# A change to a kernel

A Trainium2 kernel in Tile. Each change is traced through the code before it is run; then its result is given, and at the end why.

## The inputs

From the reference program:

~~~python
D_MODEL = 1024
BATCH = 1
SEQ = 1024
DEPTH = 2
MEM_LEN = 256
N_MIXERS = 3
HEAD_DIM = 64
N_MIX_HEADS = 12
MIX_WIDTH = N_MIX_HEADS * HEAD_DIM
N_MEM_HEADS = 4
MEM_WIDTH = N_MEM_HEADS * HEAD_DIM
OUT_WIDTH = MIX_WIDTH + MEM_WIDTH
Q_BLOCK = 128
MLA_Q_RANK = 256
MLA_KV_RANK = 128
MLA_NOPE_DIM = 64
MLA_ROPE_DIM = 32
MLA_QK_DIM = MLA_NOPE_DIM + MLA_ROPE_DIM
MLA_V_DIM = 64
ROPE_THETA = 10000.0
MOBA_BLOCK = 256
MOBA_TOPK = 3
D_FF = 2816
CONV_WIDTH = 3
EPS = 1e-6
POS_OFFSET_MAX = 1024
FOX_IN = 3 * MIX_WIDTH + N_MIX_HEADS + MEM_WIDTH
MLA_IN = MLA_Q_RANK + MLA_KV_RANK + MLA_ROPE_DIM + MEM_WIDTH
MOBA_IN = 3 * MIX_WIDTH + MEM_WIDTH
kernel_name = 'hybrid_fox_mla_moba_memxattn_convffn'
~~~

The reference program's inputs, by name, type and shape:

~~~text
x: float32 [1, 1024, 1024]
mem: float32 [1, 256, 1024]
positions: int32 [1, 1024]
norm_mix: float32 [2, 1024]
norm_ffn: float32 [2, 1024]
w_out: float32 [2, 1024, 1024]
mem_norm: float32 [1024]
w_mem_kv: float32 [1024, 512]
mem_q_gain: float32 [2, 64]
mem_k_gain: float32 [2, 64]
fox_w_in: float32 [1, 1024, 2572]
fox_b_f: float32 [1, 12]
fox_q_gain: float32 [1, 64]
fox_k_gain: float32 [1, 64]
mla_w_in: float32 [1, 1024, 672]
mla_qa_norm: float32 [1, 256]
mla_kva_norm: float32 [1, 128]
mla_w_q_up: float32 [1, 256, 1152]
mla_w_kv_up: float32 [1, 128, 1536]
mla_q_gain: float32 [1, 96]
mla_k_gain: float32 [1, 96]
moba_w_in: float32 [0, 1024, 2560]
moba_q_gain: float32 [0, 64]
moba_k_gain: float32 [0, 64]
ffn_w_up: float32 [2, 1024, 5632]
ffn_conv_w: float32 [2, 3, 5632]
ffn_conv_b: float32 [2, 5632]
ffn_w_down: float32 [2, 2816, 1024]
~~~

## The kernel

This version passes the check below. Parts that the changes do not touch are left out, as marked.

~~~python
from contextlib import ExitStack, nullcontext
import concourse.bass as bass
import concourse.tile as tile
from concourse import mybir
from concourse._compat import with_exitstack
F32 = mybir.dt.float32
F32R = mybir.dt.float32r
BF16 = mybir.dt.bfloat16
I32 = mybir.dt.int32
AF = mybir.ActivationFunctionType
OP = mybir.AluOpType
AX = mybir.AxisListType.X
# ... lines 13 to 62 left out
def hybrid_kernel(ctx: ExitStack, tc: tile.TileContext, A, out):
# ... lines 64 to 94 left out
    psum = ctx.enter_context(tc.tile_pool(name="psum", bufs=2, space=PSUM))
    def psS():
        return psum.tile([P, 1024], F32, name="psS", tag="S", bufs=2)
    def psO():
        return psum.tile([P, 512], F32, name="psO", tag="O", bufs=1)
    def psX():
        return psum.tile([P, 512], F32, name="psX", tag="X", bufs=3)
    ps_turn = [0]
    def psB():
        ps_turn[0] = (ps_turn[0] + 1) % 4
        return psX() if ps_turn[0] else psO()
# ... lines 106 to 159 left out
    def gains():
# ... lines 161 to 164 left out
        px = psX()
        transpose(px[:, 0:16], rows, ident[:16, :16])
        nc.vector.tensor_copy(g_cols, px[:, 0:16])
# ... lines 168 to 184 left out
    def sumsq(acc, src, n):
        junk = small.tile([P, 1024], BF16, name="junk", bufs=1)
        nc.scalar.activation(junk[:, :n], src, AF.Square, accum_out=acc)
# ... lines 188 to 211 left out
    def slot(name="slot", dt=F32):
        return pl.slots.tile([P, 1024], dt, name=name, tag="slot")
# ... lines 214 to 223 left out
    def attention(heads, leads, offset=0, bg=None, fill={}):
        def maxpass(h):
            mA = small.tile([P, 12], F32, name="mA")
            def chunk(segs, n, col):
                px = psX()
                width = segs[0][2]
                for qt, k0, nk, off, mc, mw in segs:
                    mm(px[:, off:off + nk], h.max_q(qt), h.max_k(k0, nk), True, True)
                    if mw:
                        mm(px[:, off + mc:off + mc + mw], idb, mQ[:, :mw], False, True)
                nc.vector.tensor_reduce(mA[:, col:col + n],
                                        px[:, :n * width].rearrange("p (a b) -> p a b", a=n), axis=AX, op=OP.max)
            def final():
                if len(h.max_chunks) > 4:
                    nc.vector.tensor_tensor(mA[:, 4:8], mA[:, 4:8], mA[:, 8:12], op=OP.max)
                px = psX()
                transpose(px[:8, :P], mA[:, 0:8], ident)
                row = small.tile([8, P], F32R, name="mrow")
                nc.vector.tensor_scalar(row, px[:8, :P], -1.0, None, op0=OP.mult)
# ... lines 243 to 273 left out
        def av_units(h, g, ph, plo):
            half, parts = h.groups[g]
            def hi(i):
                if i == 0 and (g == 0 or h.groups[g - 1][0] != half):
                    h.o[half] = psO()
# ... lines 279 to 293 left out
        def evacuate(h, half):
# ... lines 295 to 300 left out
            if half == 1:
                r, b = divmod(h.row, 2)
                nc.sync.dma_start(pl.sum[r][8 * b:8 * b + 8, :], h.oh[64:65, :])
                if b:
                    nc.sync.dma_start(pl.OT[r][64:128, :], h.oh[0:64, :])
                    later.append([LATER[0], lambda: norm1(r)])
                    later.append([LATER[1], lambda: norm2(r, 0)])
                    later.append([LATER[2], lambda: norm2(r, 1)])
# ... lines 309 to 317 left out
        def norm2(r, half):
            raw = pl.OT[r]
            hs = slice(half * 512, half * 512 + 512)
            px = psX()
            mm(px, sel4, pl.rows[r][:, hs], True, True)
            mul("v", raw[:, hs], raw[:, hs], px)
# ... lines 324 to 327 left out
        later, pend, los = [], [], []
        with tc.high_priority(offset=offset):
# ... lines 330 to 335 left out
        def tick():
            for a in list(later):
                a[0] -= 1
                if a[0] <= 0:
                    later.remove(a)
# ... lines 341 to 390 left out
        while len(later) > 3:
            tick()
        pin[0] = False
        return [a[1] for a in sorted(later, key=lambda a: a[0])]
# ... lines 395 to 408 left out
    def load_T(src, Th, Tl, tl0, tl1, gcol, n, half):
        px = psX()
        for i in range(4):
            transpose(px[:n, i * P:(i + 1) * P], src(half * 4 + i), ident)
        hs = slice(half * 512, half * 512 + 512)
        nc.scalar.activation(Th[0:n, hs], px[:n, :], AF.Identity, scale=gcol)
        nc.vector.scalar_tensor_tensor(Tl[tl0:tl1, hs], px[:n, :], gcol, Th[0:n, hs].bitcast(F32),
# ... lines 416 to 454 left out
    class MemHead(Head):
# ... lines 456 to 461 left out
        def prep(self):
# ... lines 463 to 475 left out
            def kt():
                g = gc(f"mem_k{self.L}", HD)
                px = psX()
                for t in range(2):
                    transpose(px[:64, t * P:(t + 1) * P], kmem[:, t, h * HD:(h + 1) * HD], ident)
                nc.scalar.activation(KA[0:64, :MEM], px[:64, :256], AF.Identity, scale=g)
                nc.vector.scalar_tensor_tensor(KB[64:128, :MEM], px[:64, :256], g, KA[0:64, :MEM].bitcast(F32),
# ... lines 483 to 527 left out
    def out_proj(L, load_x, after, rest, raws, new_w):
        for half in range(2):
# ... lines 530 to 544 left out
            def add(t, pb):
                nc.vector.tensor_tensor(X[t][:, hs], X[t][:, hs], pb, op=OP.add)
                if half == 1:
                    after(t)
# ... lines 549 to 562 left out
                    for i, (l, r) in enumerate(terms(order[-1:], t)):
                        mm(pbs[t], l, r, False, i == 2)
                    add(t, pbs[t])
                t0 = 4
            for t in range(t0, NT):
                pb = psB()
                mm3(pb, terms(order, t))
                add(t, pb)
    class FFN:
        PRODUCTS = {1: ("A11", "B11", "a"), 6: ("S2", "T2", "b"), 2: ("A12", "B21", "a"), 7: ("S3", "T3", "b"),
                    5: ("S1", "T1", "c"), 4: ("A22", "T4", "d"), 3: ("S4", "B22", "c")}
        FIRST = (1, 2, 6, 7, 4, 5, 3)
        ORDER = (1, 4, 6, 5, 7, 2, 3)
        LOOK = 5
        def __init__(self, L, side):
            self.L, self.side, self.other = L, side, "left" if side == "right" else "right"
            self.rp, self.fc = open_pool("f_raw", 3, side=side), open_pool("f_const", 1, side=side)
            self.cw = self.fc.tile([P, 4, 2 * NCH], F32, name="cw")
            self.raws, self.ops, self.sums, self.GW = {}, {}, {}, {}
            for c, j in ((0, 1), (0, 0), (1, 1)):
                self.load_up(c, j)
            self.x47, self.t1, self.t2, self.x03, self.hx = (open_pool(n, 1, side=side)
                                                             for n in ("x47", "f_T1", "f_T2", "x03", "f_gain"))
            for t in range(NT):
                X[t] = (self.x03 if t < 4 else self.x47).tile([P, D], F32, name=f"x{t}")
            self.T1, self.T2 = (p.tile([P, 4, 512], F32, name="f_T") for p in (self.t1, self.t2))
            self.gain = self.hx.tile([P, D], F32, name="f_gain")
            row_bcast(self.gain, A["norm_ffn"][L], D)
            self.norm = Norm(lambda t: X[t], self.gain)
        def ready(self, t):
            self.norm.stats(t)
            nc.sync.dma_start(xr_d[t * P:(t + 1) * P, :], X[t])
            self.norm.scale(t, X[t])
            if t >= 4:
                u = t - 4
                b12, b22 = X[t][:, 0:512], X[t][:, 512:1024]
                sub("v", self.T1[:, u], b12, X[u][:, 0:512])
                sub("v", self.T2[:, u], b22, self.T1[:, u])
                sub("p", b12, b22, b12)
        def load_up(self, c, j):
            raw = self.rp.tile([P, ND, P], F32, name="f_raw")
            col = j * DFF + c * P
            nc.sync.dma_start(raw, A["ffn_w_up"][self.L][:, col:col + P].rearrange("(c p) j -> p c j", p=P))
            self.raws[c, j] = raw
        def blocks(self, c):
            A1, A2 = (self.raws[c, j] for j in range(2))
            return {"A11": A1[:, 0:4], "A12": A1[:, 4:8], "A21": A2[:, 0:4], "A22": A2[:, 4:8]}
        def make_sums(self, c, *names):
            b = self.blocks(c)
            s = self.sums.setdefault(c, {})
            for n in names:
                s[n] = self.sp.tile([P, 4, P], F32, name=f"f_{n}")
            for n in names:
                if n == "S1":
                    nc.vector.tensor_tensor(s[n], b["A21"], b["A22"], op=OP.add)
                elif n == "S2":
                    sub("v", s[n], s["S1"], b["A11"])
                elif n == "S3":
                    sub("p", s[n], b["A11"], b["A21"])
                else:
                    sub("p", s[n], b["A12"], s["S2"])
        def make_op(self, c, k, le="p"):
            n = self.PRODUCTS[k][0]
            src = self.sums[c][n] if n[0] == "S" else self.blocks(c)[n]
            op = self.op.tile([P, 2, 4, P], F32R, name="f_op")
            split(op[:, 0], op[:, 1], src, "a", le)
            self.ops[c, k] = op
        def taps(self):
            L = self.L
            raw = self.cr.tile([P, S], F32, name="f_cv")[0:2 * NCH, 0:512].rearrange("p (a b) -> p a b", a=4)
            nc.scalar.dma_start(raw[:, 0:3, :], A["ffn_conv_w"][L].rearrange("k (c j) -> c k j", j=P))
            nc.scalar.dma_start(raw[:, 3, :], A["ffn_conv_b"][L].rearrange("(c j) -> c j", j=P))
            px = psB()
            for k in range(4):
                transpose(px[:, k * 44:(k + 1) * 44], raw[:, k, :], ident[:44, :44])
            copy("v", self.cw, px[:, :176].rearrange("p (a b) -> p a b", a=4))
        def block(self, name):
            src = {"B11": lambda t: X[t][:, 0:512], "B21": lambda t: X[t][:, 512:1024],
                   "T3": lambda t: X[t + 4][:, 0:512], "B22": lambda t: X[t + 4][:, 512:1024],
                   "T1": lambda t: self.T1[:, t], "T2": lambda t: self.T2[:, t], "T4": lambda t: self.T2[:, t]}[name]
# ... lines 643 to 649 stand in the diff
                px = px.rearrange("p (d i) -> p d i", d=4)
# ... lines 651 to 656 stand in the diff
                    self.acc[acc] = psB()
                else:
# ... lines 659 to 665 stand in the diff
            self.begun.add(acc)
# ... lines 667 to 672 stand in the diff
            def add(o, x, y):
                nc.vector.tensor_tensor(o, x, y, op=OP.add)
            if k == 1:
                self.p1 = self.pu.tile([P, 512], F32, name="f_p1")
                copy("a", self.p1, acc["a"])
            elif k == 6:
                self.u2 = self.pu.tile([P, 512], F32, name="f_u2", bufs=1)
                add(self.u2, acc["b"], self.p1)
            elif k == 2:
                self.cg = self.cr.tile([P, S], F32, name="f_cg")
                copy("a", self.cg[:, head], acc["a"])
            elif k == 7:
                self.u3 = self.pu.tile([P, 512], F32, name="f_u3", bufs=1)
                add(self.u3, acc["b"], self.p1)
                self.cv = self.cr.tile([P, S], F32, name="f_cv")
            elif k == 3:
                add(self.cg[:, tail], acc["c"], self.u2)
            self.done.add(k)
            for need, o, x in (({7, 5}, tail, "c"), ({7, 4}, head, "d")):
                if k in need and self.done >= need:
                    add(self.cv[:, o], acc[x], self.u3)
            if k in (4, 5, 7) and self.done >= {4, 5, 7}:
                self.val = self.conv(c, 1, self.cv)
            if k == 3:
                gate = self.conv(c, 0, self.cg)
                mul("v", self.val, gate, self.val)
                self.g[c] = self.val
                self.acc, self.begun, self.done = {}, set(), set()
        def conv(self, c, j, src):
            ch, cw = j * NCH + c, self.cw
            v = self.cvp.tile([P, S], F32, name="f_v")
            nc.scalar.activation(v, src, AF.Identity, bias=cw[:, 3, ch:ch + 1], scale=cw[:, 2, ch:ch + 1])
            for k in (1, 2):
                nc.vector.scalar_tensor_tensor(v[:, k:], src[:, :S - k], cw[:, 2 - k, ch:ch + 1], v[:, k:],
                                               op0=OP.mult, op1=OP.add)
            if j == 0:
                nc.scalar.activation(v, v, AF.Silu)
            return v
        def store(self, c):
            nc.sync.dma_start(g_d[c * P:(c + 1) * P, :], self.g.pop(c))
        def look(self, n):
            if n >= len(self.seq):
                return
            c, k = self.seq[n]
            i = n - 7 * c
            if i == (0 if c else 2):
                self.make_sums(c, "S1", "S2")
            self.make_op(c, k)
            if i == 2:
                self.make_sums(c, "S3", "S4")
            if i == (3 if c else 4) and c + 1 < NCH:
                self.load_up(c + 1, 0)
            if i == 5 and c + 2 < NCH:
                self.load_up(c + 2, 1)
        def run(self, finish):
            self.hx.release()
            self.op, self.sp, self.pu, self.cr = (open_pool(n, b, side=self.other) for n, b in
                                                  (("f_op", 6), ("f_S", 1), ("f_pu", 2), ("f_cr", 1)))
            self.B, self.g, self.pools = {}, {}, []
            self.acc, self.begun, self.done = {}, set(), set()
            self.seq = [(c, k) for c in range(NCH) for k in (self.ORDER if c else self.FIRST)]
# ... lines 734 to 766 stand in the diff
                    self.load_down(0, 0, 0)
                    self.load_down(0, 1, 0)
                if n == len(self.seq) - 4:
                    p_end = tc.cur_priority
                    self.dlook(0)
                if n == len(self.seq) - 3:
                    self.dlook(1)
            for p in self.pools[::-1]:
                p.release()
            self.even, self.odd, self.op2 = (open_pool(n, b, side=self.other) for n, b in
                                             (("f_even", 1), ("f_odd", 1), ("f_op2", 4)))
            self.slots = [[pool.tile([P, S], F32, name=f"f_d{i}") for i in range(8)] for pool in (self.even, self.odd)]
            if self.side == "left":
                self.slots = [s[::-1] for s in self.slots]
            xp = open_pool("f_x", 1, side=self.side)
            for t in range(NT) if self.side == "right" else range(NT - 1, -1, -1):
                X[t] = xp.tile([P, D], F32, name=f"f_x{t}")
            urgent = lambda: tc.high_priority(offset=tc.cur_priority - p_end)
            with urgent():
                for n in range(2, len(self.blocks_of[0])):
                    dma = self.load_down(0, n, 0)
                with tc.issue_after(dma.ins):
                    for n in range(len(self.blocks_of[0])):
                        self.load_down(0, n, 1)
                    for t in range(NT):
                        dma = nc.sync.dma_start(X[t], xr_d[t * P:(t + 1) * P, :])
                self.dlook(2)
            self.behind(*self.seq[-1])
            with tc.issue_after(dma.ins):
                self.store(NCH - 1)
            self.slots[0] += [self.cr.tile([P, S], F32, name=n) for n in ("f_cv", "f_cg")]
            for n, (s, k, i) in enumerate(self.dseq):
                if (s, k, i) == (len(self.blocks_of) - 1, 3, 0):
                    self.p_tail = tc.cur_priority
                self.down(s, k, i, finish)
                if n:
                    with urgent() if n < 4 else nullcontext():
                        self.dlook(n + 2)
            pin[0] = False
            for p in (self.op2, self.odd, self.even, self.cr, self.pu, self.sp, self.op):
                p.release()
            self.xp = xp
        def close(self):
            for p in (self.xp, self.cvp, self.rp2, self.fc, self.rp):
                p.release()
        DOWN = {1: ("A11", "B11", 0, True, (0, 0)), 5: ("S1", "T1", 1, True, (1, 1)), 6: ("S2", "T2", 0, False, (0, 1)),
                3: ("S4", "B22", 1, False, (0, 1)), 7: ("S3", "T3", 0, False, (1, 1)), 2: ("A12", "B21", 1, True, (0, 0)),
                4: ("A22", "T4", 0, False, (1, 0))}
        BLOCKS = (4, 4, 3)
        TURN = (((None, None, None, None, 0, 1, 2, 3), (4, 5, 6, 7, 8, 9, 0, 1), (4, 5, 6, 7, 8, 9)),
                (range(8), range(8), range(2, 8)))
        DS = ((("S1", "p1a"), ("S2", "p1b"), ("S3", "u3"), ("S4", "u2")),) * 2 + ((("S1", "p1a"), ("S2", "u3"), ("S3", "S4")),)
        def plan_down(self):
            self.blocks_of, c = [], 0
            for n in self.BLOCKS:
                self.blocks_of.append([c + 2 * i for i in range(n)])
                c += 2 * n
            self.dseq = [(s, k, i) for s, cs in enumerate(self.blocks_of) for k in self.DOWN for i in range(len(cs))]
            self.dops, self.dT, self.D, self.dtiles = {}, {}, {}, {}
        def sum_tile(self, n):
            if n not in self.dtiles:
                self.dtiles[n] = (self.sp.tile([P, 4, P], F32, name="f_" + n).rearrange("p a b -> p (a b)") if n[0] == "S"
                                  else self.pu.tile([P, 512], F32, name="f_" + n[:2], bufs=2 if n[0] == "p" else 1))
            return self.dtiles[n]
        def load_down(self, s, i, odd):
            if s >= len(self.blocks_of) or not 0 <= i < len(self.blocks_of[s]):
                return
            c = self.blocks_of[s][i] + odd
            for j, src in enumerate((g_d, A["ffn_w_down"][self.L])):
                if c == 0 or c == 2:
                    pool = self.rp2 if c and j else self.rp
                    raw = pool.tile([P, ND, P], F32, name="f_raw").rearrange("p a b -> p (a b)")
                else:
                    raw = self.slots[odd][self.TURN[odd][s][2 * i + j]]
                dma = nc.sync.dma_start(raw, src[c * P:(c + 1) * P, :])
                self.D[s, i, odd, j] = raw
            return dma
        def operand(self, s, i, name, j):
            h0, h1 = slice(0, 512), slice(512, 1024)
            e, o = (self.D.get((s, i, odd, j)) for odd in range(2))
            if name in ("A11", "B11"):
                return e[:, h0]
            if name in ("A21", "B12", "S3", "T3"):
                return e[:, h1]
            if name in ("A12", "B21"):
                return o[:, h0]
            if name in ("A22", "B22"):
                return o[:, h1]
            return self.dT[s, i, j]
        def down_sums(self, s, k, i):
            g, w = ({n: self.operand(s, i, n, j) for n in names} if k != 1 else None
                    for j, names in enumerate((("A11", "A12", "A21", "A22"), ("B11", "B12", "B21", "B22"))))
# ... lines 859 to 862 left out
            if k == 5:
                nc.vector.tensor_tensor(S_, g["A21"], g["A22"], op=OP.add)
                sub("v", T_, w["B12"], w["B11"])
            elif k == 6:
                sub("v", S_, S_, g["A11"])
                sub("v", T_, w["B22"], T_)
            elif k == 3:
                sub("v", S_, g["A12"], S_)
            elif k == 7:
                sub("v", g["A21"], g["A11"], g["A21"])
                sub("v", w["B12"], w["B22"], w["B12"])
            elif k == 2:
                sub("v", T_, w["B21"], T_)
# ... lines 876 to 880 left out
                hl = (self.op if n < 6 or n % 5 < 3 else self.op2).tile([P, 2, 4, P], F32R, name="f_op").rearrange(
                    "p a b c -> p a (b c)")
# ... lines 883 to 894 left out
        def down(self, s, k, i, finish):
# ... lines 896 to 898 left out
            if k == 1 and i == 0:
                two = [psS(), psS()]
                sets = [[t[:, a * 512:a * 512 + 512] for t in two for a in range(2)], [psB() for a in range(4)]]
# ... lines 902 to 920 left out
    pl.slots = slots = open_pool("slots", 18)
# ... lines 922 to 929 left out
    def load_w(c, after=lambda d: None):
        W = []
        n = 256 if c == 6 else 396 if c == 0 else 384
        for d in range(ND):
            after(d)
# ... lines 935 to 955 left out
    def project(W, t):
        n = W[0][0].shape[1]
        pb = psB()
# ... lines 959 to 1074 left out
    def mem_q_norm(ssm, tiles, t0=0, n=NT, eng="pp"):
# ... lines 1076 to 1106 left out
    for p in (wp, wr, hp):
        p.release()
# ... lines 1109 to 1127 left out
    for p in (pl.p, pl.pf, vp, qkp, l0):
        p.release()
# ... lines 1130 to 1136 left out
    wp.release()
    raws.release()
    slots.release()
# ... lines 1140 to 1153 left out
        return tc.high_priority(offset=max(tc.cur_priority - p, 0))
# ... lines 1155 to 1165 left out
            raw = ffn.rp.tile([P, ND, P], F32, name="f_raw").rearrange("p a b -> p (a b)")[:, :N1 + N2]
# ... lines 1167 to 1179 left out
    pl.slots = slots = open_pool("slots1", 9, side="right")
# ... lines 1181 to 1220 left out
    class Group:
# ... lines 1222 to 1239 left out
        def project(self, u):
            wh, wl = self.w[:, 0], self.w[:, 1]
            t2 = slice(2 * u, 2 * u + 2)
            pq, pk = psX(), psX()
# ... lines 1244 to 1249 left out
            copy("a", self.q[:, t2].rearrange("p t h d -> p (t h d)"), pq[:, :384])
# ... lines 1251 to 1255 left out
            copy("a", self.k[:, t2, :, 0:64], kv[:, :, :, 0:64])
            copy("a", self.vh[:, t2, :, 0:64], kv[:, :, :, 64:128])
            sub("v", self.vl[:, t2], kv[:, :, :, 64:128], self.vh[:, t2, :, 0:64].bitcast(F32))
# ... lines 1259 to 1300 left out
    def project1(t, a, n):
        pb = psB()
# ... lines 1303 to 1311 left out
    def latents_T(t0):
        px = psS()
        for c, g in enumerate(("qa0", "qa1", "kva")):
            pc = px[:, c * 256:(c + 1) * 256]
            for i in range(2):
                transpose(pc[:, i * P:(i + 1) * P], lat[t0 + i][:, c * P:(c + 1) * P], ident)
        for c, g in enumerate(("qa0", "qa1", "kva")):
            pc = px[:, c * 256:(c + 1) * 256]
# ... lines 1320 to 1358 left out
    def swap():
# ... lines 1360 to 1362 left out
        for p in (w1, xtp, hp):
            p.release()
        pl.pf, pl.p, pl.nplo = open_pool("pf1", 2), open_pool("p1", 3), 3
        pl.pools = [open_pool("gB", 1), open_pool("vB", 2), open_pool("qkB", 1)]
        gpools.append(pl.pools[0])
        vpools.append(pl.pools[1])
        qk_set(pl.pools[2], 1)
# ... lines 1370 to 1374 left out
    at = {r: i for i, r in enumerate(ORDER)}
# ... lines 1376 to 1400 left out
    def turn_over():
        for p in (vpools[0], gpools[0], gw, tmp, lt):
            p.release()
# ... lines 1404 to 1419 left out
    for p in pl.pools[::-1] + [pl.p, pl.pf, qkA, l1]:
        p.release()
# ... lines 1422 to 1428 left out
    for p in (wB, wA, raws, op_, slots):
        p.release()
    ffn.run(lambda t: nc.sync.dma_start(out_d[t * P:(t + 1) * P, :], X[t]))
    ffn.close()
    for p in (dram, small, const):
        p.release()
# ... lines 1435 to 1455 left out
~~~

## The check

Each version is built for the chip and then run in the instruction-level simulator with its race detector on. The run must end, and the outputs must be finite and agree with the reference within bounds. A version can fail by a data race, a semaphore race, a deadlock, NaN or inf, wrong values, a read of memory that it has not written, or a refusal by the build. The simulator fills memory that was never written with NaN and refuses most reads of bytes that still belong to an earlier tile. Tile gives a tile its slot at its first write; tiles of one tag take their slots in the order in which the code first writes them, while other ready work may be reordered; a deadlock over slots is found when the kernel is built.

## Change 1, to the kernel above

~~~diff
--- before.py
+++ after.py
@@ -643,7 +643,7 @@
             pool = open_pool("f_" + name, 1, side=self.other)
             self.pools.append(pool)
             B = self.B[name] = pool.tile([P, 2, 4, 512], F32R, name="f_" + name)
-            for t in range(4):
+            def piece(t):
                 px = psB()
                 for d in range(4):
                     transpose(px[:, d * P:(d + 1) * P], src(t)[:, d * P:(d + 1) * P], ident)
@@ -651,6 +651,7 @@
                 hi, lo = (B[:, i, :, t * P:(t + 1) * P] for i in range(2))
                 copy("a", hi, px)
                 sub("v", lo, px, hi.bitcast(F32))
+            return [lambda t=t: piece(t) for t in range(4)]
         def bank(self, acc):
             if acc not in self.acc:
                 if acc in "ac":
@@ -659,7 +660,7 @@
                     ab = psS()
                     self.acc.update(b=ab[:, 0:512], d=ab[:, 512:1024])
             return self.acc[acc]
-        def product(self, c, k):
+        def product(self, c, k, between=()):
             n, b, acc = self.PRODUCTS[k]
             op, B, o = self.ops.pop((c, k)), self.B[b], self.bank(acc)
             fresh = acc not in self.begun
@@ -667,6 +668,8 @@
             for d in range(4):
                 for i, (x, y) in enumerate(((0, 0), (0, 1), (1, 0))):
                     mm(o, op[:, x, d], B[:, y, d], fresh and d == 0 and i == 0, d == 3 and i == 2)
+                for f in between[d:d + 1]:
+                    f()
         def behind(self, c, k):
             acc = self.acc
             tail, head = slice(512, 1024), slice(0, 512)
@@ -734,33 +737,30 @@
             self.plan_down()
             pin[0] = True
             self.look(0)
-            self.block("B11")
+            for f in self.block("B11"):
+                f()
             self.taps()
             self.look(1)
-            self.block("B21")
             self.look(2)
             def negated_T4():
                 for u in range(4):
                     sub("pv"[u % 2], self.T2[:, u], X[u][:, 512:1024], self.T2[:, u])
                 self.x03.release()
-            def last_block():
-                self.block("B22")
+            def last_pools():
                 self.x47.release()
                 self.rp2, self.cvp = (open_pool(n, b, side=self.side) for n, b in (("f_raw4", 1), ("f_v", 3)))
-            first = [(lambda: self.block("T2"), lambda: self.look(3)),
-                     (negated_T4, lambda: self.block("T3"), lambda: self.look(4)),
-                     (lambda: self.block("T4"), self.t2.release, lambda: self.look(5), lambda: self.look(6)),
-                     (lambda: self.block("T1"), self.t1.release, lambda: self.look(7)),
-                     (last_block, lambda: self.look(8)),
-                     (lambda: self.look(9), lambda: self.look(10)),
-                     (lambda: self.look(11),)]
+            blocks = ("B21", "T2", "T3", "T4", "T1", "B22")
+            after = {1: negated_T4, 3: self.t2.release, 4: self.t1.release, 5: last_pools}
+            looks = ((3,), (4,), (5, 6), (7,), (8,), (9, 10), (11,))
             for n, (c, k) in enumerate(self.seq):
-                self.product(c, k)
+                self.product(c, k, self.block(blocks[n]) if n < len(blocks) else ())
+                if n in after:
+                    after[n]()
                 if n == len(self.seq) - 1:
                     break
                 self.behind(c, k)
-                for f in first[n] if n < 7 else (lambda: self.look(n + self.LOOK),):
-                    f()
+                for m in looks[n] if n < 7 else (n + self.LOOK,):
+                    self.look(m)
                 if c and n - 7 * c == 2:
                     self.store(c - 1)
                 if n == len(self.seq) - 6:
~~~

### Trace

1. The diff, hunk by hunk.
 - `block`: the `for t` body becomes `piece(t)`. The pool and `B` are still made at the call, and four closures are returned. Each closure takes one `psB()` tile (PSUM tag X or O), does four transposes, and writes columns `t*P` of `B` hi and lo.
 - `product`: gains `between`. After the three matmuls of each `d`, one closure runs. `bank(acc)` is called before any of them.
 - `run`: B11 is built at once. B21, T2, T3, T4, T1 and B22 are built inside products 0 to 5. `negated_T4`, the releases of `t2` and `t1`, and `last_pools` move to `after`. `looks` replaces the look lambdas.

2. Closures and indices. `lambda t=t: piece(t)` binds t; `src` and `B` belong to one `block` call. `between[d:d + 1]` for d = 0..3 runs pieces 0, 1, 2, 3 once each, and the empty tuple runs none. All four pieces are traced, so no column of B is left unwritten. This closes.

3. Is every operand built before the product that reads it? FIRST is (1, 2, 6, 7, 4, 5, 3), whose right operands are B11, B21, T2, T3, T4, T1, B22. Product n interleaves the operand of product n+1. `self.B[b]` is looked up after the earlier call set it, so program order is correct at all seven.

4. Sources and in-place changes. Trip 0 builds B21 from `X[t][:, 512:1024]`, t < 4. Trip 1 builds T2 from `self.T2`, and only then does `negated_T4` overwrite `self.T2` and release `x03`, after the B21 reads. Trip 3 reads the negated T2 as T4, then `t2` goes. Trip 4 reads T1, then `t1` goes. Trip 5 reads `X[t + 4]` for B22, then `x47` goes. The release order x03, t2, t1, x47 reverses the opening order, and each pool opens at the same point relative to those releases as before. Pool space is therefore unchanged.

5. Looks. Old: look 3 after trip 0, 4 after 1, 5 and 6 after 2, 7 after 3, 8 after 4, 9 and 10 after 5, 11 after 6. The new tuple is identical. Operands 0 to 2 are made ahead of the loop in both. `behind` formerly preceded the block and now follows `after[n]`; for n = 1 it reads acc "a", unrelated to T2 or X. This closes.

6. Accumulation on TensorE. Transposes now sit between matmuls of an open group. The Trainium skill states that clearing of written bits is confined to the bank and quadrants written. A piece has its own PSUM tile of a full 2 KiB bank, so a live accumulator's bits are not cleared. This closes as long as a piece gets a bank other than the accumulator's, which leads to slots.

7. Slot lifetimes. Accumulators "a" and "c" come from `psB()`; "b" and "d" come from `psS`. `psB` advances a turn mod 4: turns 1, 2, 3 give tag X (bufs=3), turn 0 gives tag O (bufs=1). For c = 0, "a" is used by k = 1 and k = 2 (trips 0 and 1), last read by `copy("a", self.cg[:, head], acc["a"])`. "c" is used by k = 5 and k = 3 (trips 5 and 6), last read by `add(self.cg[:, tail], acc["c"], self.u2)`.

8. Can a piece need the accumulator's slot while the accumulator needs the piece? Four consecutive pieces take four consecutive turns, so exactly one takes tag O. In trip 5 "c" is allocated first, then the four B22 pieces. If "c" holds O, one B22 piece waits for it. "c" is freed only after product k = 3, and that product reads every column of B22. That is a closed cycle. The same holds for "a" with B21 in trips 0 and 1. Previously B21 was written before "a" was taken and B22 before "c", so no such cycle existed. If the accumulator has tag X, three X pieces share the two remaining X slots in turn, with slots taken from the free pool.

9. Which turn does each get? Let s be the turn on entering `run`. B11 adds 4 and taps 1, so "a" is at s+2. B21, T2, T3, T4 and T1 add 20, so "c" is at s+3 mod 4. "a" is on O when s = 2, and "c" is on O when s = 1.

10. Layer 0. `project` runs once per t for each weight group: 396 + 5·384 + 256 = 2572 = FOX_IN, so 7 groups by 8 t is 56 turns, 0 mod 4. `out_proj` takes `psB` for t 4..7, and its other half-loop use is on left-out lines, apparently in fours. With s = 0, "a" is on turn 2 and "c" on turn 3, both X, so the cycle does not arise there.

11. Turns used by layer 0's FFN. Chunk 0 takes taps, "a" and "c", which is 3. The other 21 chunks (NCH = 2816/128 = 22) take 2 each, 42 in all. Blocks and the four `psB()` in `down` add multiples of four. The total is 45, which is 1 mod 4.

12. Layer 1. `project1` runs over 8 tiles per column piece, a multiple of 8, and `out_proj` adds fours; the exact callers are on left-out lines. So s = 1 on entering `run` there: "a" is on turn 3 (X), "c" on turn 0 (O). B22's pieces take turns 1, 2, 3, 0, so piece 3 wants O while "c" holds it. Its transposes cannot be given a slot, `B22[:, :, :, 384:512]` is never written, product (0, 3) never becomes ready, and `behind(0, 3)` never frees "c".

13. Does reordering save it? Other ready work can move ahead, but the release of "c" depends on data from the blocked piece itself. `bufs=1` for O leaves no second slot. The cycle stands.

14. Sensitivity to the left-out counts. With layer 1 entering at s0+1, s0 of 0, 1 or 2 meets the cycle in one layer or the other. Only s0 = 3 escapes, so the finding does not hang on one exact count.

15. Weighing. Data order, bounds, space and accumulation bits close. The slot cycle between accumulator "c" in tag O and the last piece of B22 is met at build time, ahead of any run. The forecast is a deadlock over PSUM slots.

Verdict before the run: it deadlocks (chance of passing: 10 in 100).

### Result

The version deadlocked.

~~~text
DeadlockException: Deadlock detected!
Tile f_raw_18144 (needed by I-18145, InstDMACopy from kernel.py::605) is waiting for a slot of tag 'f_raw' (without tag= or offset=, a tile's tag is its name) of pool 'f_raw' (bufs=3); all of that tag's slots are held by f_raw_17874, f_raw_17926, f_raw_18102.
Tile f_S4_18225 (needed by I-18227, InstTensorTensor from kernel.py::76) is waiting for a slot of tag 'f_S4' (without tag= or offset=, a tile's tag is its name) of pool 'f_S' (bufs=1); all of that tag's slots are held by f_S4_18096.
Tile psO_18073 (needed by I-18074, InstMatmult from kernel.py::87) is waiting for a slot of tag 'O' of pool 'psum' (bufs=1); all of that tag's slots are held by psO_18039.
Tile f_op_18141 (needed by I-18142, InstTensorCopy from kernel.py::70) is waiting for a slot of tag 'f_op' (without tag= or offset=, a tile's tag is its name) of pool 'f_op' (bufs=6); all of that tag's slots are held by f_op_17928, f_op_17983, f_op_18032, f_op_18092, f_op_18099, f_op_18123.
If the tiles on a line above must be live at the same time, raise bufs= for their tag or give some of them another tag.
  line 1452, in kernel: with _tile.TileContext(nc, schedule_with_timeline_sim=True) as tc:
~~~

## Trying a fix

Step 8 found it, and step 12 names the place. psO_18039 is accumulator "c" of trip 5; psO_18073, needed by I-18074, is B22's fourth piece, at the spacing of three earlier rounds of ten numbers. The f_raw, f_S4 and f_op lines follow, since product (0, 3) never frees its operand, f_op_17928. "a" gets the same cure.

~~~diff
--- before.py
+++ after.py
@@ -653,8 +653,9 @@
                 sub("v", lo, px, hi.bitcast(F32))
             return [lambda t=t: piece(t) for t in range(4)]
-        def bank(self, acc):
+        def bank(self, acc, shared=False):
             if acc not in self.acc:
                 if acc in "ac":
-                    self.acc[acc] = psB()
+                    ps_turn[0] += int(shared)
+                    self.acc[acc] = psX() if shared else psB()
                 else:
                     ab = psS()
@@ -663,5 +664,5 @@
         def product(self, c, k, between=()):
             n, b, acc = self.PRODUCTS[k]
-            op, B, o = self.ops.pop((c, k)), self.B[b], self.bank(acc)
+            op, B, o = self.ops.pop((c, k)), self.B[b], self.bank(acc, len(between) > 0)
             fresh = acc not in self.begun
             self.begun.add(acc)
~~~

In chunk 0, "a" and "c" now always hold tag X, so the piece on tag O waits only for tiles that finish without it, and the X pieces share two slots. The turn still advances once per accumulator, so later psB calls keep their tags. Pool order and operands are unchanged. The remaining risk is a fault beyond this deadlock that the build had not reached, such as slots on left-out lines; it looks small. Chance of passing: 87 in 100.

The patched version passed the check.

The run confirms that the deadlock is gone and that the check finds no second fault behind it; the patched version was not run on a chip. The patch cures the fault. It keeps the pieces inside the products; while "a" or "c" is live in chunk 0, the three X pieces of a block share the two X slots that are left. The cure for "a" was not tested apart from that for "c".

## Why change 1 failed

A slot can be waited for only if its holder can finish without the waiter; here the holder's last reader needs what the waiter writes. The rule comes from the message's slot waits and the code: tag O has one slot, and `add(self.cg[:, tail], acc["c"], self.u2)` runs after a product that reads every column of B22. Before the change `self.block("B22")` stood in the code ahead of product 5, so its piece on O had the slot before "c" and freed it without "c".

On a chip. The build stops while the instructions are being ordered, so no program exists and nothing reaches a chip.

The trace in hindsight. The forecast was right, and steps 8 and 12 decided it. The count in step 9 holds: "c" is at s+3 mod 4. The FFN's total of 1 mod 4 in step 11 holds for the callers of `psB` that are printed; parts of `down` are left out.

Steps 10, 12 and 14 rested on left-out callers of `psB`. The first result settles that "c" met O with B22, not "a" with B21: the tiles that looks 9 and 10 make after product 5 are among those held. The message does not name the layer, so the claim that it is layer 1 stays open. The patched version does not depend on that count, because "a" and "c" of chunk 0 no longer take O on any turn.

To carry over. When code that builds a tile is moved between the first write and the last use of other tiles of its tag, check whether all slots of that tag can be held by tiles that are freed only after work that reads what the new tile produces.
